# A change to a kernel

A Trainium2 kernel in raw Bass. Each change is traced through the code before it is run; then its result is given, and at the end why.

## The inputs

From the reference program:

~~~python
D_MODEL = 1024
BATCH = 1
SEQ = 256
DEPTH = 2
N_EVEN = (DEPTH + 1) // 2
N_ODD = DEPTH // 2
EPS = 1e-6
GDN_HEADS = D_MODEL // 256
GDN_DK = 128
GDN_DV = 128
GDN_CONV = 4
GDN_CHUNK = 64
SB_HEADS = D_MODEL // 128
SB_DH = 64
SB_BLOCK = 128
RET_HEADS = D_MODEL // 256
RET_DK = 256
RET_DV = 512
RET_CHUNK = 128
ROPE_BASE = 10000.0
FFN_HIDDEN = ((8 * D_MODEL // 3 + 255) // 256) * 256
GDN_QK = GDN_HEADS * GDN_DK
GDN_VW = GDN_HEADS * GDN_DV
SB_W = SB_HEADS * SB_DH
HYB_SPLITS = (GDN_QK, GDN_QK, GDN_VW, GDN_VW, GDN_HEADS, GDN_HEADS, SB_W, SB_W, SB_W)
HYB_IN = sum(HYB_SPLITS)
CONV_CH = 2 * GDN_QK + GDN_VW
MIX_W = GDN_VW + SB_W
RET_QK = RET_HEADS * RET_DK
RET_VW = RET_HEADS * RET_DV
RET_SPLITS = (RET_QK, RET_QK, RET_VW, RET_VW)
RET_IN = sum(RET_SPLITS)
MIX_WIDTH = D_MODEL
LRU_WIDTH = MIX_WIDTH // 2
LRU_BLOCKS = 8
LRU_BLOCK_DIM = LRU_WIDTH // LRU_BLOCKS
CONV_WIDTH = 4
LRU_C = 8.0
N_HEADS = 8
HEAD_DIM = (MIX_WIDTH - LRU_WIDTH) // N_HEADS
def setup_inputs(seed=0):
    out = dict(first_inputs(seed))
    for name, value in second_inputs(seed + 1).items():
        if name != "x":
            out[name + "_2"] = value
    return out
def setup_inputs(seed=0):
    import zlib
    import numpy as np
    out = dict(_drawn_inputs(seed))
    spreads = {}
    factors = {'sb_q_norm': 4.908,
     'sb_k_norm': 5.047,
     'lru_ba_2': 24.877,
     'lru_bx_2': 8.0,
     'cmp_pos_k_2': 33.556,
     'cmpk_b1_2': 50.342,
     'cmpk_b2_2': 64.0,
     'cmp_pos_v_2': 4.536,
     'cmpv_b1_2': 6.725,
     'cmpv_b2_2': 4.46,
     'gn_lru_g_2': 5.456,
     'gn_nsa_g_2': 5.116}
    for name, (base, spread) in spreads.items():
        noise = np.random.default_rng([zlib.crc32(name.encode()), seed]).standard_normal(out[name].shape)
        drawn = base * np.exp(spread * noise) if base else spread * noise
        out[name] = __import__('jax').numpy.asarray(drawn.astype(out[name].dtype))
    for name, factor in factors.items():
        out[name] = (out[name] * factor).astype(out[name].dtype)
    return out
~~~

## The kernel

This version passes the check below. Parts that the changes do not touch are left out, as marked.

~~~python
from contextlib import ExitStack
import numpy as np
import concourse.bass as bass
from concourse import mybir
F32 = mybir.dt.float32
F32R = mybir.dt.float32r
U32 = mybir.dt.uint32
ALU = mybir.AluOpType
AF = mybir.ActivationFunctionType
AX = mybir.AxisListType
P = 128
T = 256
# ... lines 13 to 20 left out
NRAW = 4
# ... lines 22 to 25 left out
UNIT = 1024
# ... lines 27 to 50 left out
class Signal:
    def __init__(self, handle):
        self.handle, self.value, self.at, self.known = handle, 0, {}, False
    def up(self, name=None):
        self.value += 1
        if name is not None:
            self.mark(name)
        return self.handle, 1
    def mark(self, name):
        if self.known:
            assert self.at[name] == self.value, (name, self.at[name], self.value)
        self.at[name] = self.value
    def __getitem__(self, name):
        return self.handle, self.at[name] if self.known else 1
    @property
    def now(self):
        assert self.value > 0
        return self.handle, self.value
class Trio:
    def __init__(self, name, make):
        self.pe, self.act, self.dve = (Signal(make(f"{name}_{e}")) for e in ("pe", "act", "dve"))
class Quiet:
    def then_inc(self, *a):
        return self
# ... lines 75 to 79 left out
class Weave:
    def __init__(self):
        self.live = []
    def add(self, strand):
        self.live.append(strand)
    def run(self, steps):
        for _ in range(steps):
            if not self.live:
                return
            g = self.live.pop(0)
            try:
                next(g)
                self.live.append(g)
            except StopIteration:
                pass
# ... lines 95 to 98 left out
    def finish(self):
        while self.live:
            self.run(1)
def in_turn(*strands):
    strands = list(strands)
    while strands:
        for g in list(strands):
            try:
                next(g)
# ... lines 108 to 114 left out
class Room:
# ... lines 116 to 127 left out
    def mark(self):
        return [s[0] for s in self.spans]
# ... lines 130 to 138 left out
def program(nc, dr, out):
    ctx = ExitStack()
    def sem(name):
        return ctx.enter_context(nc.semaphore(name))
# ... lines 143 to 165 left out
    keepm, keepr = place("keep", 1024), place("keep_r", 1024, F32R, o_keep)
    o_oh = at[0]
    ohm, ohr0 = place("oh", 1024), place("oh_r0", 1024, F32R, o_oh)
    rawm = place("raw", NRAW * UNIT)
# ... lines 170 to 175 left out
    raws = [rawm[:, i * UNIT:(i + 1) * UNIT] for i in range(NRAW)]
    ident, ones, iota, tri = (cst0[:, quarter(i)] for i in range(4))
    cact, epsc, lneps = small_v[:, 132:140], small_v[:, 140:141], small_v[:, 141:142]
    gmat = gmem.rearrange("p (t e) -> p t e", t=T)
    def bank(i, k=1):
        return PS[:, i, :] if k == 1 else PS[:, i:i + k, :]
    def top(i):
        return gmem[:, 32768 - 1024 * (i + 1):32768 - 1024 * i]
    def col(name, i=0, n=1):
        a = COL[name][0] + i
        return cols[:, a:a + n]
    def row(name, a=0, n=None):
        o, k = ROW[name]
        n = k if n is None else n
        return dr["rows"][o + a:o + a + n].partition_broadcast(P)
    def const(name, n=None):
        o, k = CST[name]
        return dr["cst"][:, o:o + (n or k)]
    units, scaled, plain, whole = [], {}, set(), set()
    BACK = list(range(NEXP - 4, NEXP)) + list(range(NEXP - 4))
    FIRST = [(m, q) for m in (2, 0, 3, 1) for q in range(4)]
# ... lines 197 to 212 stand in the diff
    units += [(dr["hyb_out"][k], UNIT) for k in HYB_OUT]
    ffn_out = [dr["ffn_out"][l].rearrange("(k p) n -> k p n", p=P) for l in range(2)]
    units += [(dr["ffn_in"][0][m], UNIT) for m in range(2 * FM)] + [(ffn_out[0][k], UNIT) for k in range(FM)]
    units += [(dr["ret_qk"][i], UNIT) for i in range(16)]
    units += [(dr["ret_a"][n][i], UNIT) for n in range(8) for i in range(4)]
    ret_out = dr["ret_w_out"][0].rearrange("(k p) n -> k p n", p=P)
    units += [(ret_out[k], UNIT) for k in range(16)]
    units += [(dr["ffn_in"][1][m], UNIT) for m in range(2 * FM)] + [(ffn_out[1][k], UNIT) for k in range(FM)]
    for l in range(2):
        units += [(dr["w_in2c"][l, i], UNIT) for i in MIX_COLS[0:8]]
        units += [(dr["w_in2a"][l][i][:, 0:280 * n], 280 * n) for i, n in enumerate((3, 3, 2))]
        whole.update(range(len(units) + 2, len(units) + 5))
        units += [(dr["w_in2c"][l, i], UNIT) for i in MIX_COLS[8:16]]
        w_out2 = dr["w_out2"][l].rearrange("(k p) n -> k p n", p=P)
        for n in range(2):
            for i in range(2):
                scaled[len(units)] = [(512 * k, 512 * k + 512, col(f"gnl{l}", 2 * i + k)) for k in range(2)]
                units.append((dr["w_out2a"][l, n, i], UNIT))
        for k in range(4, 8):
            scaled[len(units)] = [(0, UNIT, col(f"gnn{l}", k - 4))]
            units.append((w_out2[k], UNIT))
        units += [(dr["wq"][l, i], UNIT) for i in range(16)]
        units += [(dr["uv"][l][e, :, 0:1024], UNIT) for e in range(NEXP)]
        units += [(dr["uv"][l][e, :, 1024:2048], UNIT) for e in BACK]
    NU = len(units)
# ... lines 238 to 244 stand in the diff
        return wr[:, k, 0, 0:n], wr[:, k, 1, 0:n]
    class Ahead:
        def __init__(self):
            self.unit, self.next = -1, 0
        def step(self):
            self.unit += 1
        def to_split(self, step=1):
            self.unit += step
# ... lines 253 to 259 stand in the diff
    N = Trio("norm", sem)
    C = Trio("conv", sem)
    G = Trio("gdn", sem)
    K = Trio("stick", sem)
    A = Trio("ada", sem)
    R = Trio("ret", sem)
    S = Trio("nsa", sem)
    L = Trio("lru", sem)
    Q = Trio("route", sem)
    Z = Trio("spread", sem)
    trios = [W, X, N, C, G, K, A, R, S, L, Q, Z]
    raw_in = [sem(f"raw_in{i}") for i in range(NRAW)]
    aux_in = [sem(f"aux_in{i}") for i in range(NAUX)]
# ... lines 273 to 278 stand in the diff
    zeroed, kin_made = Signal(sem("zeroed")), Signal(sem("kin_made"))
    spilled = [sem(f"spilled{i}") for i in range(8)]
    back_in = [sem(f"back_in{i}") for i in range(8)]
    out_sem = sem("out_sem")
    M = Room(gmem, [(0, 32768 - 4096)])
    con = M.get(11 * 128, (11, 128))
    maskneg, sbmask, negtri, negones = (con[:, i, :] for i in range(4))
    alog, dtb, gdnn, sbq, sbk = M.get(4), M.get(4), M.get(128), M.get(64), M.get(64)
    gabw = M.get(64, (8, 8))
    hy_h = M.get(2048, (2, 1024))
    oab = hy_h
    qkv = [M.get(1024, (4, 256)) for _ in range(3)]
    gate = M.get(1024, (2, 512))
# ... lines 292 to 298 stand in the diff
    M.back(m1)
    sk_qT, sk_kT = M.get(1024, (4, 256)), M.get(1024, (4, 256))
    sk_aT = M.get(3072, (8, 384))
    sk_ta, sk_sp = (v.rearrange("p a n -> p (a n)")[:, 0:768].rearrange("p (h t) -> p h t", h=2) for v in sqkv[0:2])
    gfour = [M.get(512, (4, 128)) for _ in range(23)]
    gsq = gfour[0:4]
    ktok, vb, vnew = gfour[4:6], gfour[6:8], gfour[8:10]
    ET, LT, AT = gfour[0:2], gfour[10:12], gfour[12:14]
    NT, Dm, DT = gfour[14:16], gfour[16:18], gfour[18:20]
    qd, wT, S1 = gfour[20], gfour[21], gfour[22]
    kbe, kdec = gfour[2], gfour[3]
    Xm = ET
    gb = M.get(8 * 9)
    g_, beta, gcs, gtot, eg, ekd, be = (gb[:, 8 * i:8 * i + 8] for i in range(7))
    g3, beta3, gc3, ekd3, be3 = (v.rearrange("p (a h) -> p a h", a=2) for v in (g_, beta, gcs, ekd, be))
    nf0 = ohm
    hy_tmp = gmem[:, 0:2048].rearrange("p (a n) -> p a n", a=2)
    M = Room(gmem, [(2 * FM * 256, 32768 - 10240)])
    ff_aux = M.get(NAUX * UNIT, (NAUX, UNIT))
# ... lines 318 to 324 left out
    re_aux = M.get(NAUX * UNIT, (NAUX, UNIT))
# ... lines 326 to 334 left out
    rob = [v[:, 512 * i:512 * i + 512] for v in (keepm, ohm, crf, rcon) for i in range(2)]
# ... lines 336 to 381 left out
    keep = keepm.rearrange("p (j t) -> p j t", j=4)
# ... lines 383 to 419 left out
    for e in range(NEXP):
# ... lines 421 to 423 left out
        PACE.append(n)
        done_ += n
    def order(s):
        bg = Weave()
        s["prologue"]()
        s["first_sums"]()
        for i, (m, q) in enumerate(FIRST):
            s["modulate"](m, q)
            if i == 11:
                s["first_norm"](0)
        s["first_norm"](1)
        for p in range(6):
            for i in range(2):
                s["qkv"](p, i)
                bg.run(3)
            if p % 2:
                bg.add(s["conv"](p // 2))
        for i in range(4):
            s["gate_rows"](i)
            bg.run(3)
            if i in (1, 2):
# ... lines 445 to 465 stand in the diff
                s["add_up"](ADDED[0])
        bg.until_done(stick)
        s["hybrid_turn"](1)
        s["add_up"](ADDED[1])
        for k in HYB_OUT[0:4]:
            s["hybrid_out"](k)
            bg.run(4)
        bg.finish()
        s["hybrid_turn"](0)
        for k in HYB_OUT[4:8]:
            s["hybrid_out"](k)
        for l in range(2):
            s["ada_norm"](("ffn", l))
            if l == 0:
                bg.add(s["mods"](0))
            for m in range(FM):
                for i in range(2):
                    s["ffn_in"](l, m, i)
                bg.run(1)
            for k in range(FM):
                s["ffn_out"](l, k)
                bg.run(1)
            bg.finish()
            if l == 0:
                retention(s, bg)
        for l in range(2):
# ... lines 492 to 494 left out
            for p in range(8):
                for i in range(2):
                    s["peer_q"](l, p, i)
                    bg.run(1)
                if p == 0:
                    bg.add(routing(s, l))
            for e in range(NEXP):
                s["peer_u"](l, e)
                bg.run(PACE[e])
            bg.finish()
# ... lines 505 to 569 left out
    def retention(s, bg):
# ... lines 571 to 575 left out
        bg.add(scores)
        bg.add(s["mods"](1))
        for n in range(4):
            for i in range(4):
                s["ret_v"](n, i)
                bg.run(2)
        bg.until_done(scores)
        products = s["ret_products"]()
        for u in range(16):
            s["ret_g"](u // 4, u % 4)
            if u < 8:
                next(products)
                next(products)
            elif u == 8:
                s["ret_root"]()
            elif u < 15:
# ... lines 592 to 594 left out
            bg.run(1)
        bg.until_done(products)
        s["ret_scale"](6)
        s["ret_scale"](7)
        for k in range(16):
            s["ret_out"](k)
            if k < 2:
                s["ret_turn"](6 + k)
            if k == 8:
                bg.finish()
    def routing(s, l):
        yield from s["scan"](l)
        yield from s["router"](l, 0)
        yield from in_turn(s["spread"](l, 0), s["router"](l, 1))
        yield from s["spread"](l, 1)
    turn_banks = {("ffn", 0): (4, 6), "ret": (2, 4), ("ffn", 1): (4, 6), ("l1", 0): (6, 0), ("l1", 1): (6, 0), ("l2", 0): (4, 6)}
    def bias_of_norm(tag):
        late = xr.rearrange("p s k t -> p (s k t)")[:, 3072:4096]
        return late if tag[0] == "l2" else keepr
    def turn_bank(tag, a, g):
        return turn_banks[tag][a] + g
    norms = {"hyb": (hy_h, hy_sh, hy_aa), ("ffn", 0): (ff_h, top(1), top(2)), "ret": (re_h, top(4), top(5)),
             ("ffn", 1): (ff_h, top(7), top(8))}
    mod_rows = [(hy_sh, 0), (hy_aa, 1)] + [(top(i), 2 + i) for i in range(4)]
# ... lines 619 to 625 stand in the diff
        return top(3 + n // 2)[:, 512 * (n % 2):512 * (n % 2) + 512]
    def is_scale(n):
        return n // 2 in (2, 5)
    def tensor_program(pe):
        n_unit = [0]
        drained = {}
        def claim(*banks):
            for b in banks:
                if b in drained:
                    pe.wait_ge(*drained.pop(b))
        def mm(o, pairs, first=True, final=True, skip=False):
            for i, (a, b) in enumerate(pairs):
                ins = pe.matmul(o, a, b, start=first and i == 0, stop=final and i == len(pairs) - 1,
                                skip_group_check=skip)
            return ins
        def mm3(o, triples, first=True, final=True, skip=False):
            pairs = []
# ... lines 643 to 649 left out
        def next_unit():
            j = n_unit[0]
            n_unit[0] += 1
            pe.wait_ge(*W.dve[j])
            return (j, *halves_of(j))
        fresh = []
        def col_unit(o, src):
            j, hi, lo = next_unit()
            hi, lo = (v.rearrange("p (k n) -> p k n", k=KD) for v in (hi, lo))
            if fresh:
                early_unit(hi, lo, src, o, o).then_inc(*W.pe.up(j))
                return
            mm3(o, [(hi[:, k, :], lo[:, k, :], src[:, 0, k, :], src[:, 1, k, :])
                    for k in range(KD)]).then_inc(*W.pe.up(j))
# ... lines 664 to 673 left out
        def wide_unit(b, src):
# ... lines 675 to 677 left out
            if fresh:
                early_unit(hi, lo, src, both_[:, 0, :], both_[:, 1, :]).then_inc(*W.pe.up(j))
# ... lines 680 to 683 left out
            ins.then_inc(*W.pe.up(j))
        def row_unit(banks, src, i, of, n, kn, ku):
# ... lines 686 to 692 left out
            ins.then_inc(*W.pe.up(j))
        def out_unit(b, src, k, k0, of):
            j, hi, lo = next_unit()
            if fresh:
# ... lines 697 to 708 left out
                ins.then_inc(*W.pe.up(j))
# ... lines 710 to 715 left out
            ins.then_inc(*W.pe.up(j))
        def out_last(b, c_of, ks, sig, ready=None):
            held = [next_unit() for _ in ks]
            for a in range(2):
                for n in range(2):
                    e = slice(512 * n, 512 * n + 512)
                    for k, (j, hi, lo) in zip(ks, held):
# ... lines 723 to 725 left out
                        ins = mm3(bank(b + 2 * a + n), [(ch[:, quarter(a)], cl[:, quarter(a)], hi[:, e], lo[:, e])],
                                  False, k == ks[-1], True)
                        if (a, n) == (1, 1):
                            ins.then_inc(*W.pe.up(j))
                    if (a, n) != (1, 1):
                        ins.then_inc(*X.pe.up(("half", sig, a, n)))
        def rows_of(src):
            return lambda k: (src[:, 0, k, :], src[:, 1, k, :])
        def turn4(b, src, t0, sig):
            for j in range(4):
                ins = pe.transpose(bank(b)[:, quarter(j)], src[:, t0 + 128 * j:t0 + 128 * j + 128], ident)
            ins.then_inc(*sig)
        def prologue():
            pe.wait_ge(*X.act["cact"])
        def first_sums():
            pass
        def modulate(m, q):
# ... lines 743 to 749 stand in the diff
            pe.wait_ge(raw_in[j % NRAW], 16 * (j // NRAW + 1))
            mm(bank(b), [(bc(cact[:, 2 * q + k:2 * q + k + 1], [P, P]), raws[j % NRAW][:, k * 512:(k + 1) * 512])
                         for k in range(2)], q == 0, q == 3, True).then_inc(*W.pe.up(j))
            if q == 3:
                drained[b] = X.dve["mod", m]
# ... lines 755 to 761 stand in the diff
            pass
        def first_norm(g):
            if g == 0:
                pe.wait_ge(start_in, 16)
            else:
                busy(3, 2)
            for a in range(2):
                pe.wait_ge(*N.dve["hyb", "h", a, g])
                b = 4 + 2 * a + g
                claim(b)
                turn4(b, hy_h[:, a, :], 512 * g, N.pe.up(("hyb", "t", a, g)))
                drained[b] = N.dve["hyb", "lo", a, g]
            if g:
                fresh.append("hyb")
        def norm_turn(tag, src, diag):
            bias = bias_of_norm(tag)
            pe.wait_ge(*N.dve[tag, "bias"])
# ... lines 779 to 793 left out
        def ada_norm(tag):
            norm_turn(tag, norms[tag][0], mod_diag)
            fresh.append(tag)
# ... lines 797 to 830 left out
        def gdn():
# ... lines 832 to 845 left out
            for a in range(2):
                for c, src in enumerate((k_, v_)):
# ... lines 848 to 954 left out
        def stick():
            sq, sk, sv_ = sqkv
            yield
            for c, src in enumerate((sq, sk)):
# ... lines 959 to 966 left out
            for g0 in range(0, 8, 2):
# ... lines 968 to 979 left out
                pe.wait_ge(*K.dve["sp", g0])
# ... lines 981 to 990 left out
            for a in range(2):
                claim(2 + a)
                for hh in range(8):
                    e = slice(64 * hh, 64 * hh + 64)
                    pairs = [(sk_aT[:, hh, quarter(a)], sv_[:, 0, e])]
                    if a:
                        pairs.append((sk_aT[:, hh, 256:384], sv_[:, 1, e]))
# ... lines 998 to 1001 left out
        def hybrid_turn(g):
# ... lines 1003 to 1008 left out
            fresh.append("hyo")
        def hybrid_out(k):
# ... lines 1011 to 1014 left out
            elif k == 1:
# ... lines 1016 to 1036 left out
        def ffn_out_(l, k):
# ... lines 1038 to 1044 left out
            elif k == FM - 3:
# ... lines 1046 to 1072 left out
        def ret_products():
            pe.wait_ge(*R.dve["AT", 3])
            pe.wait_ge(*X.act["rv", 3, 1])
            for hh in range(4):
                for a in range(2):
# ... lines 1078 to 1081 left out
                    if a:
                        pairs.append((rAT[:, hh, 256:384], rv[:, 1, e]))
# ... lines 1084 to 1105 left out
        def ret_out_(k):
# ... lines 1107 to 1112 left out
            elif k == 13:
# ... lines 1114 to 1116 left out
        def mix_start(l):
            if l == 0:
# ... lines 1119 to 1125 left out
                fresh.append("x2")
            else:
                fresh.append(("l2", 0))
# ... lines 1129 to 1142 left out
        def cmp_hidden(l):
            claim(7)
            pe.wait_ge(cmp_in[l], 64)
            pe.wait_ge(*kin_made[l])
# ... lines 1147 to 1198 left out
        def att_scores(l, st):
# ... lines 1200 to 1203 left out
            pe.wait_ge(*zeroed[l, "kz"])
# ... lines 1205 to 1256 left out
        def early_half(l, a, units_):
# ... lines 1258 to 1264 left out
            for k, j, hi, lo in units_:
# ... lines 1266 to 1268 left out
                if a == 0:
                    ins.then_inc(*W.pe.up(j))
        def first_half(l, a, units_):
            for k, j, hi, lo in units_:
# ... lines 1273 to 1276 left out
                if a == 0:
                    ins.then_inc(*W.pe.up(j))
# ... lines 1279 to 1282 left out
        def mix_out(l, k):
# ... lines 1284 to 1287 left out
            elif k == 6:
# ... lines 1289 to 1294 left out
        def peer_start(l):
            fresh.append(("l1", l))
# ... lines 1297 to 1351 left out
        def peer_v(l, e):
# ... lines 1353 to 1359 left out
            if e == 0:
# ... lines 1361 to 1371 left out
                ins.then_inc(*W.pe.up(j))
# ... lines 1373 to 1379 left out
            ins.then_inc(*W.pe.up(j))
# ... lines 1381 to 1383 left out
        order({"prologue": prologue, "first_sums": first_sums, "first_norm": first_norm, "modulate": modulate, "ada_norm": ada_norm, "qkv": qkv_, "conv": conv,
               "gate_rows": gate_rows, "gab_rows": gab_rows, "stick_rows": stick_rows, "gdn": gdn, "stick_q": stick_q, "stick": stick, "add_up": add_up,
# ... lines 1386 to 1397 left out
    def scalar_program(act):
# ... lines 1399 to 1401 left out
        def split(step=1):
            for j in ahead.to_split(step):
# ... lines 1404 to 1406 left out
                act.wait_ge(raw_in[j % NRAW], 16 * (j // NRAW + 1))
                if k >= NSPLIT:
                    act.wait_ge(*W.pe[halved[k - NSPLIT]])
                hi = halves_of(j)[0]
                *first, (a, b, c) = parts_of(j)
                for a_, b_, c_ in first:
                    f(hi[:, a_:b_], raws[j % NRAW][:, a_:b_], AF.Identity, scale=c_)
                if c is None:
                    f(hi[:, a:b], raws[j % NRAW][:, a:b], AF.Copy).then_inc(*W.act.up(j))
                else:
                    f(hi[:, a:b], raws[j % NRAW][:, a:b], AF.Identity, scale=c).then_inc(*W.act.up(j))
        def done():
            return W.pe[ahead.unit]
# ... lines 1420 to 1422 left out
        def inverse_root(T_, name, v):
            act.wait_ge(*T_.dve[name, "var"])
            f(v, v, AF.Ln).then_inc(*T_.act.up())
            act.wait_ge(*T_.act.now)
# ... lines 1427 to 1438 left out
        def prologue():
            act.wait_ge(col_in, 16)
            f(cact, col("c", 0, 8), AF.Silu).then_inc(*X.act.up("cact"))
# ... lines 1442 to 1452 left out
        def row_scale(tag, v, bias, scale, diag, a):
            f(v, v, AF.Ln, scale=scale, bias=bias).then_inc(*N.act.up())
            act.wait_ge(*N.act.now)
            f(v, v, AF.Exp, scale=-0.5).then_inc(*N.act.up((tag, "root", a)))
            if diag:
                act.wait_ge(*N.act.now)
# ... lines 1459 to 1464 left out
        def modulate(m, q):
            split()
        def ada_norm(tag):
            name = {("ffn", 0): ("hyb out",), "ret": ("ffn out", 0), ("ffn", 1): ("ret out",)}[tag]
            used = {("ffn", 0): hy_tmp, "ret": ff_h, ("ffn", 1): re_tmp}[tag]
            for a in range(2):
                part = small_v[:, 4 + a:5 + a]
                for n in range(2):
                    i, e = 2 * a + n, slice(512 * n, 512 * n + 512)
                    act.wait_ge(*X.dve[(*name, i)])
                    f(used[:, a, e], x[:, a, e], AF.Square,
                      accum_out=small_v[:, i:i + 1]).then_inc(*N.act.up((tag, "sq", i)))
                    act.wait_ge(*N.act.now)
# ... lines 1478 to 1512 left out
        def gdn():
# ... lines 1514 to 1527 left out
            for i in range(4):
# ... lines 1529 to 1531 left out
                act.wait_ge(*G.act.now)
# ... lines 1533 to 1587 left out
        def add_up(m):
            pass
        def stick():
# ... lines 1591 to 1597 left out
            for c, dst in enumerate((sk_qT, sk_kT)):
# ... lines 1599 to 1601 left out
            for g0 in range(0, 8, 2):
                z = PS[:, 2:4, 0:384]
                act.wait_ge(*K.pe["z", g0])
                if g0:
                    act.wait_ge(*K.dve["sp", g0 - 2])
                f(sk_ta, z, AF.Abs).then_inc(*K.act.up())
                act.wait_ge(*K.act.now)
                f(sk_ta, sk_ta, AF.Exp, scale=-1.0).then_inc(*K.act.up())
                act.wait_ge(*K.act.now)
# ... lines 1611 to 1730 left out
        def mix_col(l, i):
# ... lines 1732 to 1740 left out
            for j in range(i - 3 if i == 15 else i - 1, i + 1):
# ... lines 1742 to 1746 left out
                elif c < 8:
                    f(gl[:, c - 4, :], src, AF.Gelu_apprx_tanh, bias=bias).then_inc(*X.act.up(("col", l, j)))
                elif c < 12:
                    f(nqT[:, c - 8, :], src, AF.Identity, bias=qb8[:, 4 * l + c - 8:4 * l + c - 7],
                      scale=0.125).then_inc(*X.act.up(("col", l, j)))
                elif c in (12, 15):
# ... lines 1753 to 1762 left out
        def cmp_hidden(l):
            act.wait_ge(*S.pe["h", l])
            for i in range(2):
# ... lines 1766 to 1769 left out
                else:
                    act.wait_ge(*zeroed[l, "hv"])
                    f(hv4[:, :, :, 0:15], bc(h.unsqueeze(2), [64, 2, 4, 15]), AF.Gelu_apprx_tanh,
                      bias=col(f"b1v{l}")[r]).then_inc(*S.act.up(("h", l, 1)))
        def cmp_out(l):
            act.wait_ge(*S.pe["kv", l])
            act.wait_ge(*zeroed[l, "kc"])
# ... lines 1777 to 1781 left out
        def lru_decay(l):
            for j, (dst, bias) in enumerate(((ra, "ba"), (ri, "bx"))):
# ... lines 1784 to 1850 left out
        def mix_out(l, k):
            if k == 4:
                split()
            elif k < 7:
# ... lines 1855 to 1889 left out
        def spread(l, a):
            act.wait_ge(*Q.dve["keep", l, a])
            for i in range(34):
                if i < 32:
# ... lines 1894 to 1896 left out
                    elif a:
# ... lines 1898 to 1901 left out
                    act.wait_ge(*Z.act.now)
# ... lines 1903 to 1918 left out
        def peer_u(l, e):
# ... lines 1920 to 1928 left out
            late.append(e)
# ... lines 1930 to 1933 left out
        def halve(l, e):
            act.wait_ge(*X.dve["w", l, e])
            if e >= 3:
                act.wait_ge(*W.pe[base_v[l] + e - 3])
# ... lines 1938 to 1951 left out
        order({"prologue": prologue, "first_sums": first_sums, "first_norm": first_norm, "modulate": modulate, "ada_norm": ada_norm, "qkv": qkv_, "conv": conv,
               "gate_rows": gate_rows, "gab_rows": gab_rows, "stick_rows": stick_rows, "gdn": gdn, "stick_q": stick_q, "stick": stick, "add_up": add_up,
# ... lines 1954 to 1965 left out
    def vector_program(dve):
# ... lines 1967 to 1975 left out
        def own(T_):
            dve.wait_ge(*T_.dve.now)
        def split(step=1):
            for j in ahead.to_split(step):
                hi, lo = halves_of(j)
                if j in whole:
                    dve.wait_ge(raw_in[j % NRAW], 16 * (j // NRAW + 1))
                    dve.wait_ge(*W.pe[halved[place_of[j] - NSPLIT]])
                    dve.tensor_copy(hi, raws[j % NRAW][:, 0:units[j][1]]).then_inc(*W.dve.up())
                    own(W)
                else:
                    dve.wait_ge(*W.act[j])
                *first, (a, b, c) = parts_of(j)
                for a_, b_, c_ in first:
                    stt(lo[:, a_:b_], raws[j % NRAW][:, a_:b_], c_, hi[:, a_:b_].bitcast(F32), ALU.mult, ALU.subtract)
                if c is None:
                    tt(lo[:, a:b], raws[j % NRAW][:, a:b], hi[:, a:b].bitcast(F32), ALU.subtract).then_inc(*W.dve.up(j))
                else:
                    stt(lo[:, a:b], raws[j % NRAW][:, a:b], c, hi[:, a:b].bitcast(F32), ALU.mult,
                        ALU.subtract).then_inc(*W.dve.up(j))
        def done():
            return W.pe[ahead.unit]
# ... lines 1998 to 2023 left out
        def softplus(T_, name, v, tmp):
# ... lines 2025 to 2045 left out
            stt(v, v, 0.0, q, ALU.max, ALU.add).then_inc(*T_.dve.up((name, "sp")))
# ... lines 2047 to 2072 left out
                ts(qb8[:, 4 * l:4 * l + 4], col(f"bin{l}", 8, 4), 0.125, None, ALU.mult).then_inc(*L.dve.up())
            softplus(L, "lam", lam8, lamt)
            own(L)
            ts(lam8, lam8, -8.0, None, ALU.mult).then_inc(*L.dve.up("lam"))
        def first_sums():
            v, t, y = (small_v[:, i:i + 2] for i in (2, 4, 0))
            dve.wait_ge(*N.act["hyb", "sq", 1])
            ts(v, v, 1.0 / D, EPS, ALU.mult, ALU.add).then_inc(*N.dve.up())
            newton(N, ("hyb", "rstd"), y, v, t)
        def modulate(m, q):
            if m == 1 and q > 1:
                ahead.step()
            else:
                split()
            if m in ADDED:
                j = ahead.unit
                dve.wait_ge(raw_in[j % NRAW], 16 * (j // NRAW + 1))
                acc = ada_acc[m]
# ... lines 2091 to 2108 stand in the diff
                    own(X)
                    stt(d, d, 1.0, hy_nm[:, 512 * (m - 2):512 * (m - 2) + 512], ALU.add,
                        ALU.mult).then_inc(*X.dve.up(("aa", m - 2)))
                    e = slice(512 * (m - 2), 512 * (m - 2) + 512)
                    own(X)
                    own(N)
                    for a in range(2):
                        stt(hy_h[:, a, e], x[:, a, e], small_v[:, a:a + 1], hy_aa[:, e], ALU.mult,
                            ALU.mult).then_inc(*N.dve.up())
                if m in (0, 1):
                    e = slice(512 * m, 512 * m + 512)
                    own(X)
                    own(N)
                    for a in range(2):
                        tt(hy_h[:, a, e], hy_h[:, a, e], hy_sh[:, e], ALU.add).then_inc(*N.dve.up(("hyb", "h", a, m)))
                if m == 1:
# ... lines 2125 to 2130 stand in the diff
            tmp = sk_aT.rearrange("p h t -> p (h t)")[:, 0:1024]
            dve.wait_ge(hyb_in, 112)
            stt(sbq, sbq, 0.125, sbk, ALU.mult, ALU.mult).then_inc(*K.dve.up())
            dve.wait_ge(*K.act["sq", 0])
            dve.tensor_reduce(small_v[:, 44:60], tmp.rearrange("p (h e) -> p h e", e=64), AX.X,
                              ALU.add).then_inc(*K.dve.up(("ss", 0)))
        def first_norm(g):
            for a in range(2):
                lo_of("hyb", xr, a, g, 4 + 2 * a + g)
        def ada_norm(tag):
            norm_lo(tag)
            if tag == ("ffn", 0):
                zero(ff_b, [P, 2, 512]).then_inc(*A.dve.up(("zero", 0)))
            if tag == "ret":
                zero(re_b, [P, 2, 512]).then_inc(*A.dve.up(("zero", 1)))
            split(0)
        def qkv_(p, i):
# ... lines 2148 to 2294 left out
        def stick():
# ... lines 2296 to 2311 left out
            for c, dst in enumerate((sk_qT, sk_kT)):
# ... lines 2313 to 2322 left out
            for g0 in range(0, 8, 2):
# ... lines 2324 to 2330 left out
                for c in (0, 2):
                    tt(dg[:, :, c, :], dg[:, :, c, :], mk, ALU.mult).then_inc(*K.dve.up(("sp", g0) if c else None))
# ... lines 2333 to 2348 left out
        def residual(name, gt, tmp, tag=None):
            ahead.step()
            for a in range(2):
                for n in range(2):
# ... lines 2353 to 2360 left out
                    if tag:
                        if i == 0 and A.dve.value:
                            dve.wait_ge(*A.dve.now)
# ... lines 2364 to 2370 left out
        def hybrid_out(k):
            if k == 3:
                residual("hyb out", top(0), hy_tmp, ("ffn", 0))
            elif k == 2:
# ... lines 2375 to 2379 left out
        def mods(part):
            own_b, acc = bias_of[part], acc_of[part]
# ... lines 2382 to 2389 left out
            for n in MOD_PARTS[part]:
                i = n % 2
                for q in range(4):
# ... lines 2393 to 2399 left out
                    for k in range(2):
                        if q + k:
                            own(A)
                        stt(acc[:, i, :], slot_[:, k * 512:(k + 1) * 512], cact[:, 2 * q + k:2 * q + k + 1],
                            own_b[:, i, :] if q + k == 0 else acc[:, i, :], ALU.mult,
# ... lines 2405 to 2428 left out
        def ffn_out_(l, k):
# ... lines 2430 to 2435 left out
            elif k == FM - 2:
# ... lines 2437 to 2492 left out
        def ret_out_(k):
            if k < 14:
                split()
            elif k == 14:
# ... lines 2497 to 2521 left out
        def mix_conv(l, m):
            d = xc[:, m, :]
            dve.wait_ge(*X.act["col", l, 2 + m])
            dve.wait_ge(*zeroed[l, "pad"])
# ... lines 2526 to 2574 left out
        def cmp_scores(l):
            e = csc[:, :, :, 0:15]
            mx, sm_, inv = (cmx[:, i] for i in range(3))
            dve.wait_ge(*zeroed[l, "pad"])
# ... lines 2579 to 2658 left out
        def mix_out(l, k):
            if k == 4:
                split()
            elif k == 5:
# ... lines 2663 to 2727 left out
        def top16(heads, rows_of):
            for h in heads:
                pair = rows_of(h)
                at_ = [Q.dve.now, Q.dve.now]
                for step in range(5):
                    if step == 3:
                        yield
                    for r, (vals, v16, i16_) in enumerate(pair):
# ... lines 2736 to 2738 left out
                        elif step in (1, 4):
# ... lines 2740 to 2744 left out
                        at_[r] = Q.dve.now
# ... lines 2746 to 2819 left out
        def spread(l, a):
            dve.wait_ge(*Q.dve["keep", l, a])
            for i in range(34):
                if i < 32:
# ... lines 2824 to 2826 left out
                    elif a:
                        dve.wait_ge(*Z.pe[l, 0, 30 + i])
                    elif g:
# ... lines 2830 to 2864 left out
        def peer_v(l, e):
# ... lines 2866 to 2872 left out
            elif e + 1 < NEXP:
# ... lines 2874 to 2876 left out
        order({"prologue": prologue, "first_sums": first_sums, "first_norm": first_norm, "modulate": modulate, "ada_norm": ada_norm, "qkv": qkv_, "conv": conv,
               "gate_rows": gate_rows, "gab_rows": gab_rows, "stick_rows": stick_rows, "gdn": gdn, "stick_q": stick_q, "stick": stick, "add_up": add_up,
               "hybrid_turn": hybrid_turn, "hybrid_out": hybrid_out, "mods": mods, "ffn_in": ffn_in,
               "ffn_out": ffn_out_, "ret_qk": ret_qk, "ret_scores": ret_scores, "ret_v": ret_v,
               "ret_products": ret_products, "ret_g": ret_g, "ret_root": ret_root, "ret_scale": ret_scale, "ret_turn": ret_turn, "ret_out": ret_out_,
               "mix_start": mix_start, "mix_col": mix_col, "mix_rows": mix_rows, "mix_conv": mix_conv,
               "cmp_hidden": cmp_hidden, "cmp_out": cmp_out, "cmp_scores": cmp_scores, "cmp_turn": cmp_turn,
               "cmp_values": cmp_values, "lru_gates": lru_gates, "lru_decay": lru_decay, "lru_powers": lru_powers,
               "lru_input": lru_input, "lru_scan": lru_scan, "lru_y": lru_y, "lru_lo": lru_lo, "lru_norm": lru_norm,
               "att_scores": att_scores, "att_exp": att_exp, "att_turn": att_turn, "att_values": att_values,
               "mix_out_a": mix_out_a, "mix_sum_a": mix_sum_a, "nsa_turn": nsa_turn, "mix_half": mix_half, "mix_out": mix_out,
               "layer_norm": layer_norm, "peer_start": peer_start, "peer_q": peer_q, "scan": scan,
               "router": router, "spread": spread, "peer_u": peer_u, "peer_turn": peer_turn, "peer_v": peer_v,
               "peer_end": peer_end})
    def sync_program(sp):
        n_load = [0]
        def load():
            j = n_load[0]
            n_load[0] += 1
            if j >= NU:
# ... lines 2897 to 2903 stand in the diff
            if e >= NEXP:
                return
            if e == 4:
                sp.wait_ge(*Z.dve["g", l, 1, 31])
            if e >= 8:
                sp.wait_ge(*X.dve["c", l, e - 8])
            sp.wait_ge(*spills(l, BACK[e]))
            sp.dma_start(gel[e % 8], gs[BACK[e]]).then_inc(back_in[e % 8], 16)
        for j in range(NRAW):
            load()
        for j in range(NU):
            for l in range(2):
                if j == base_v[l] - NEXP - 9:
                    sp.wait_ge(*N.dve[("l1", l), "x", 1])
                    sp.dma_start(xs, xmem).then_inc(xs_out[l], 16)
                if j == base_v[l] - 1:
                    for e in range(4, 8):
# ... lines 2921 to 2924 left out
        for a in range(2):
            sp.wait_ge(*N.dve[("l2", 1), "x", a])
            sp.dma_start(out[128 * a:128 * a + 128, :], x[:, a, :]).then_inc(out_sem, 16)
        sp.wait_ge(out_sem, 32)
    def pool_program(pool):
        def load(dst, src, s):
            pool.dma_start(dst, src).then_inc(s, 16)
        load(cols, dr["cols"], col_in)
        load(cst0, dr["cst"][:, 0:512], start_in)
        load(x, dr["x"].rearrange("(a p) n -> p a n", p=P), x_in)
        load(hy_sh, row("ada_b0", 0, 1024), sh_in)
        load(hy_aa, row("ada_b0", 1024, 1024), sh_in)
        load(hy_nm, row("nm0"), sh_in)
        pool.wait_ge(*W.pe[15])
        o = CST["maskneg"][0]
        load(con, dr["cst"][:, o:o + 11 * 128].rearrange("p (a b) -> p a b", a=11), hyb_in)
        load(gabw, dr["gabw"], hyb_in)
        for v, name in ((alog, "alog"), (dtb, "dtb"), (gdnn, "gdnn"), (sbq, "sbq"), (sbk, "sbk")):
            load(v, row(name), hyb_in)
# ... lines 2944 to 2949 stand in the diff
                if n - MOD_PARTS[part][0] >= 2:
                    pool.wait_ge(*A.dve["bias", n - 2])
                else:
                    pool.wait_ge(*A.dve["zero", part])
                of, m = MODS[n]
                o = ROW[f"ada_b{of}"][0] + 512 * m
                load(bias_of[part][0:1, n % 2, :], dr["rows"][o:o + 512].unsqueeze(0), bias_in[n % 2])
                for q in range(4):
                    u = 4 * n + q
                    if u - 4 * MOD_PARTS[part][0] >= NAUX:
                        pool.wait_ge(*A.dve["aux", u - NAUX])
                    load(aux_of[part][:, u % NAUX, :], dr["ada_w"][of, m, q], aux_in[u % NAUX])
        pool.wait_ge(*N.pe["hyo", "t", 1, 0])
        pool.wait_ge(*K.act["o", 1])
        pool.wait_ge(*X.dve["hyb out", 3])
        aux(0)
        pool.wait_ge(*X.dve["ffn out", 0, 3])
        o = CST["cos"][0]
        load(rcon, dr["cst"][:, o:o + 1536], ret_in)
        aux(1)
        for l in range(2):
# ... lines 2971 to 2974 left out
            load(w1, dr["cmp_w1"][l].rearrange("p l i n -> p l (i n)"), cmp_in[l])
            load(w2, dr["cmp_w2"][l], cmp_in[l])
            load(b2v, row(f"b2v{l}"), cmp_in[l])
            o = CST["cmpb"][0]
            load(ccon, dr["cst"][:, o:o + 246], cmp_in[l])
            pool.memset(kin, 0.0).then_inc(*zeroed.up((l, "kin")))
            pool.memset(lcb[:, :, 0:3], 0.0).then_inc(*zeroed.up())
            pool.memset(cscm, 0.0).then_inc(*zeroed.up((l, "pad")))
            pool.memset(kcT, 0.0).then_inc(*zeroed.up((l, "kc")))
            pool.memset(hvm, 0.0).then_inc(*zeroed.up((l, "hv")))
            for g in range(2):
                pool.wait_ge(*zeroed.now)
                pool.memset(kz[64 - 64 * g:128 - 64 * g, g], 0.0).then_inc(*zeroed.up((l, "kz") if g else None))
            load(wab, dr["lru_w"][l].rearrange("m p n -> p m n"), lru_in[l])
            pool.wait_ge(*X.act["col", l, 1])
            pool.wait_ge(*zeroed[l, "hv"])
            for i, (src, pos) in enumerate(((0, "posk"), (1, "posv"))):
                for g in range(2):
                    r = slice(64 * g, 64 * g + 64)
                    k4 = kv[r, src, :].rearrange("p (c l) -> p l c", l=16)
                    for half in range(2):
                        pb = bc(col(f"{pos}{l}", 16 * half, 16)[r].unsqueeze(2), [64, 16, 15])
                        if i + g + half:
                            pool.wait_ge(*kin_made.now)
                        pool.tensor_tensor(kin[r, i, 16 * half:16 * half + 16, 15 * g:15 * g + 15],
                                           k4[:, :, half:half + 15], pb,
                                           ALU.add).then_inc(*kin_made.up(l if i + g + half == 3 else None))
            load(alr[:, 0:3072], const("alibi0", 3072), att_in[l])
            load(ident_r, const("ident"), att_in[l])
            load(btok, row(f"btok{l}"), att_in[l])
            if l:
                pool.wait_ge(*N.dve[("l2", 0), "x", 1])
            load(l1g, row(f"l1g{l}"), ln1_in[l])
            load(l1b, row(f"l1b{l}"), ln1_in[l])
            pool.wait_ge(*N.dve[("l1", l), "h", 1, 1])
            load(skT, dr["subk"][l].rearrange("c p k -> p c k"), sub_in[l])
            load(i16, const("iota16"), sub_in[l])
            pool.wait_ge(*Z.dve["g", l, 1, 31])
            pool.wait_ge(*W.pe[base_v[l] - 1])
            pool.wait_ge(xs_out[l], 16)
            load(xrf[:, 0:2048], xs, ln2_in[l])
            load(l2g, row(f"l2g{l}"), ln2_in[l])
            load(l2b, row(f"l2b{l}"), ln2_in[l])
# ... lines 3018 to 3024 stand in the diff
        @block.sync
        def _(eng):
            sync_program(eng)
        @block.scalar
        def _(eng):
            scalar_program(eng)
        @block.vector
        def _(eng):
            vector_program(eng)
        @block.gpsimd
        def _(eng):
            pool_program(eng)
        @block.tensor
        def _(eng):
            tensor_program(eng)
def constants():
    c = np.zeros((P, N_CST), np.float32)
# ... lines 3042 to 3056 left out
        same = (i[:, None] // (2 * s)) == (i[None, :] // (2 * s))
# ... lines 3058 to 3093 left out
def arrays_of(inp):
# ... lines 3095 to 3117 left out
    order = np.concatenate([np.arange(1024), q, kc, ks, kw, vc, vs, vw, 2304 + np.arange(24)])
# ... lines 3119 to 3123 left out
    for l in range(2):
# ... lines 3125 to 3133 left out
        for j, n in enumerate("kv"):
# ... lines 3135 to 3143 left out
        for j, n in enumerate(("lru_wa_2", "lru_wx_2")):
# ... lines 3145 to 3156 left out
    ada = inp["ada_w"].reshape(2, 4, 2, P, 12, 512).transpose(0, 4, 1, 3, 2, 5).reshape(2, 12, 4, P, UNIT)
    hw, rw = inp["hyb_w_in"][0], inp["ret_w_in"][0]
    ffn_in = np.stack([col_units(inp["ffn_w_in"][l]) for l in range(2)])
    ffn_in = ffn_in.reshape(2, 2, FM, P, UNIT).transpose(0, 2, 1, 3, 4).reshape(2, 2 * FM, P, UNIT)
    return {
        "x": inp["x"][0], "ada_w": ada, "hyb_qkv": col_units(hw[:, 0:1536]),
        "hyb_a": np.stack([row_units(hw[:, a:a + 512], 2) for a in (1536, 2056, 2568, 3080)]),
# ... lines 3164 to 3177 left out
def kernel(**inputs):
# ... lines 3179 to 3181 left out
    arrays, dr = {}, {}
    for name, a in arrays_of({k: np.asarray(v) for k, v in inputs.items()}).items():
        arrays[f"in_{name}"] = np.ascontiguousarray(a)
        dr[name] = nc.dram_tensor(f"in_{name}", a.shape, F32, kind="ExternalInput").ap()
    out = nc.dram_tensor("out_0", (T, D), F32, kind="ExternalOutput").ap()
    program(nc, dr, out)
    r = _run(nc, [arrays], core_ids=[0])
    return r.results[0]["out_0"].reshape(1, T, D)
~~~

## The check

Each version is built for the chip and then run in the instruction-level simulator with its race detector on. The run must end, and the outputs must be finite and agree with the reference within bounds. A version can fail by a data race, a semaphore race, a deadlock, NaN or inf, wrong values, a read of memory that it has not written, or a refusal by the build. The simulator fills memory that was never written with NaN and refuses most reads of bytes that still belong to an earlier tile.

## Change 1, to the kernel above

~~~diff
--- before.py
+++ after.py
@@ -197,16 +197,21 @@
     SECOND = [(m, q) for m in (4, 5) for q in range(4)]
     THIRD = [(m + i, q) for m in (6, 8) for q in range(4) for i in range(2)]
     ADDED = (7, 9)
-    added = set()
+    POOLED = (4, 5)
+    added, pooled_units = set(), set()
     def add_plain(blocks):
         for m, q in blocks:
-            (added if m in ADDED else plain).add(len(units))
+            (added if m in ADDED else pooled_units if m in POOLED else plain).add(len(units))
             units.append((dr["ada_w"][0, m, q], UNIT))
     add_plain(FIRST)
     units += [(dr["hyb_qkv"][i], UNIT) for i in range(12)]
     units += [(dr["hyb_a"][0][i], UNIT) for i in range(4)]
-    add_plain(SECOND)
-    units += [(dr["hyb_a"][c][i], UNIT) for c in range(1, 4) for i in range(4)]
+    pool_unit = {}
+    for r_ in range(12):
+        units.append((dr["hyb_a"][1 + r_ // 4][r_ % 4], UNIT))
+        if r_ < len(SECOND):
+            pool_unit[SECOND[r_]] = len(units)
+            add_plain(SECOND[r_:r_ + 1])
     add_plain(THIRD)
     HYB_OUT = (4, 5, 6, 7, 0, 1, 2, 3)
     NEAR = len(units)
@@ -238,7 +243,7 @@
     base_v = [NU - 3 * NEXP - 43, NU - NEXP]
     def parts_of(j):
         return scaled.get(j, [(0, units[j][1], None)])
-    halved = [j for j in range(NU) if j not in plain | added]
+    halved = [j for j in range(NU) if j not in plain | added | pooled_units]
     place_of = {j: k for k, j in enumerate(halved)}
     def halves_of(j):
         n, k = units[j][1], place_of[j] % NSPLIT
@@ -253,7 +258,7 @@
             far = 2 if self.unit < NEAR else NSPLIT - 1
             while self.next <= min(self.unit + far, NU - 1):
                 self.next += 1
-                if self.next - 1 not in plain | added:
+                if self.next - 1 not in plain | added | pooled_units:
                     yield self.next - 1
     W = Trio("unit", sem)
     X = Trio("main", sem)
@@ -273,6 +278,7 @@
     bias_in = [sem("bias_in0"), sem("bias_in1")]
     start_in, hyb_in, sh_in, rows_in = sem("start_in"), sem("hyb_in"), sem("sh_in"), sem("rows_in")
     col_in, x_in = sem("col_in"), sem("x_in")
+    summed = Signal(sem("summed"))
     mod_in, nm1_in, ret_in = sem("mod_in"), sem("nm1_in"), sem("ret_in")
     cmp_in, lru_in, att_in, ln1_in, sub_in, ln2_in, xs_out = (
         [sem(f"{n}{l}") for l in range(2)] for n in ("cmp_in", "lru_in", "att_in", "ln1_in", "sub_in", "ln2_in", "xs_out"))
@@ -292,7 +298,7 @@
     sqkv = [M.get(1024, (2, 512)) for _ in range(3)]
     gab = M.get(16, (2, 8))
     gabT = M.get(256)[0:8]
-    ada_acc = {m: keepm[:, 512 * i:512 * i + 512] for i, m in enumerate(ADDED)}
+    ada_acc = {m: keepm[:, 512 * i:512 * i + 512] for ms in (ADDED, POOLED) for i, m in enumerate(ms)}
     m1 = M.mark()
     hy_sh, hy_aa, hy_nm = M.get(D), M.get(D), M.get(D)
     hy_cb = [M.get(4 * 259, (4, 259)) for _ in range(3)]
@@ -445,21 +451,21 @@
                 s["gab_rows"](i - 1)
         bg.finish()
         bg.add(s["gdn"]())
-        for i, (m, q) in enumerate(SECOND):
-            if i > 1:
-                bg.run(3)
-            s["modulate"](m, q)
         stick = s["stick"]()
         for c in range(3):
             for i in range(4):
                 s["stick_rows"](c, i)
-                bg.run(3)
+                bg.run(5)
+                if 4 * c + i < len(SECOND):
+                    s["modulate"](*SECOND[4 * c + i])
             if c == 0:
                 s["stick_q"]()
             if c == 1:
                 bg.add(stick)
         for i, (m, q) in enumerate(THIRD):
             s["modulate"](m, q)
+            if i in (0, 2):
+                s["add_up"](POOLED[i // 2])
             if i % 2:
                 bg.run(6)
             if i == 11:
@@ -619,7 +625,7 @@
     def mod_dst(m):
         return mod_rows[m // 2][0][:, 512 * (m % 2):512 * (m % 2) + 512]
     def mod_bank(m):
-        return FIRST.index((m, 0)) // 4 % 2 if m < 4 else m % 2
+        return FIRST.index((m, 0)) // 4 % 2 if m < 4 else m % 2 if m not in POOLED else 1
     MODS = [(0, 10), (0, 11)] + [(1, m) for m in range(12)]
     MOD_PARTS = [range(8), range(8, 14)]
     def ada_dst(n):
@@ -743,7 +749,7 @@
             j = n_unit[0]
             n_unit[0] += 1
             b = mod_bank(m)
-            if m in ADDED:
+            if m in ADDED + POOLED:
                 return
             if q == 0:
                 claim(b)
@@ -755,7 +761,7 @@
         def add_up(m):
             b = mod_bank(m)
             claim(b)
-            pe.wait_ge(*X.dve["acc", m])
+            pe.wait_ge(*(summed["acc", m] if m in POOLED else X.dve["acc", m]))
             mm(bank(b), [(ones, ada_acc[m])]).then_inc(*X.pe.up(("added", m)))
             drained[b] = X.dve["mod", m]
         def stick_q():
@@ -2091,18 +2097,17 @@
                 for k in range(2):
                     r, c = raws[j % NRAW][:, k * 512:(k + 1) * 512], cact[:, 2 * q + k:2 * q + k + 1]
                     if q + k == 0:
+                        dve.wait_ge(*X.pe["added", POOLED[ADDED.index(m)]])
                         ts(acc, r, c, None, ALU.mult).then_inc(*X.dve.up())
                     else:
                         own(X)
                         stt(acc, r, c, acc, ALU.mult, ALU.add).then_inc(*X.dve.up(("used", j) if k else None))
                 if q == 3:
                     X.dve.mark(("acc", m))
-            elif q == 3:
+            elif q == 3 and m not in POOLED:
                 d = mod_dst(m)
                 if m == 2:
                     dve.wait_ge(sh_in, 48)
-                if m == 4:
-                    dve.wait_ge(mod_in, 48)
                 dve.wait_ge(*done())
                 tt(d, d, bank(mod_bank(m)), ALU.add).then_inc(*X.dve.up(("mod", m)))
                 if m in (2, 3):
@@ -2125,6 +2130,8 @@
                     split(0)
         def add_up(m):
             d = mod_dst(m)
+            if m == POOLED[0]:
+                dve.wait_ge(mod_in, 48)
             dve.wait_ge(*X.pe["added", m])
             tt(d, d, bank(mod_bank(m)), ALU.add).then_inc(*X.dve.up(("mod", m)))
         def stick_q():
@@ -2897,7 +2904,7 @@
                 return
             if j >= NRAW:
                 k = j - NRAW
-                sp.wait_ge(*(X.dve["used", k] if k in added else (W.pe if k in plain else W.dve)[k]))
+                sp.wait_ge(*(X.dve["used", k] if k in added else summed["used", k] if k in pooled_units else (W.pe if k in plain else W.dve)[k]))
             src, n = units[j]
             sp.dma_start(raws[j % NRAW][:, 0:n], src).then_inc(raw_in[j % NRAW], 16)
         def reload(l, e):
@@ -2944,6 +2951,21 @@
         for i in range(3):
             load(top(i), row("ada_b0", 1024 * (2 + i), 1024), mod_in)
         load(nf0, row("nf0"), rows_in)
+        pool.wait_ge(*X.act["cact"])
+        for m, q in SECOND:
+            j, acc = pool_unit[m, q], ada_acc[m]
+            pool.wait_ge(raw_in[j % NRAW], 16 * (j // NRAW + 1))
+            for k in range(2):
+                r, c = raws[j % NRAW][:, k * 512:(k + 1) * 512], cact[:, 2 * q + k:2 * q + k + 1]
+                if q + k == 0:
+                    pool.tensor_scalar(acc, r, c, None, ALU.mult).then_inc(*summed.up())
+                else:
+                    pool.wait_ge(*summed.now)
+                    pool.tensor_scalar(r, r, c, None, ALU.mult).then_inc(*summed.up())
+                    pool.wait_ge(*summed.now)
+                    pool.tensor_tensor(acc, acc, r, ALU.add).then_inc(*summed.up(("used", j) if k else None))
+            if q == 3:
+                summed.mark(("acc", m))
         def aux(part):
             load(top(5 if part == 0 else 8), row("nm1" if part == 0 else "nf1"), nm1_in)
             for n in MOD_PARTS[part]:
@@ -3018,7 +3040,7 @@
     programs = (sync_program, scalar_program, vector_program, pool_program, tensor_program)
     for run in programs:
         run(Quiet())
-    for s in [zeroed, kin_made] + [e for t in trios for e in (t.pe, t.act, t.dve)]:
+    for s in [zeroed, kin_made, summed] + [e for t in trios for e in (t.pe, t.act, t.dve)]:
         s.value, s.known = 0, True
     with ctx:
         block = ctx.enter_context(nc.Block())
~~~

### Trace

1. The diff, hunk by hunk.
   - Units: the eight m=4,5 units are interleaved with `hyb_a` chunks 1 and 2; new `POOLED`, `pooled_units`, `pool_unit`.
   - `halved` and `Ahead.to_split` exclude `pooled_units`.
   - New semaphore `summed`.
   - `ada_acc` also maps 4 and 5 onto the two halves of `keepm`.
   - `order`: `modulate` of SECOND moves into the `stick_rows` loop with `bg.run(5)`; `add_up(4)` and `add_up(5)` follow THIRD items 0 and 2.
   - `mod_bank` gives bank 1 for 4 and 5.
   - PE: `modulate` returns early for POOLED, and `add_up` waits on `summed`.
   - DVE: a new wait before ADDED's first write; the m=4,5 evacuation moves to `add_up` with the `mod_in` wait.
   - Sync: the reuse wait for pooled units.
   - Pool: a new accumulate loop that writes `ada_acc` and rewrites `raws`.
   - `summed` joins the reset list.

2. Unit numbers. FIRST is 0..15, qkv 16..27, `hyb_a[0]` 28..31. In the loop r_=0 appends row unit 32, then `pool_unit[SECOND[r_]] = len(units)` gives 33 before `add_plain` appends it. Middle r_=4: row 40, pooled 41, which is (5,0). r_=7: row 46, pooled 47. Rows 8..11 are 48..51 and THIRD is 52..67. `order` calls `stick_rows(c, i)` and then `modulate(*SECOND[4 * c + i])` while the index is below 8: the same sequence. PE still runs `n_unit[0] += 1` before `if m in ADDED + POOLED: return`; ACT runs `split()`; DVE runs `split()` for m=4,5. All three counters stay aligned.

3. Does any wait name a PE mark that no longer exists? `modulate` on PE no longer does `W.pe.up(j)` for pooled j. Sync picks `summed["used", k] if k in pooled_units`; `halved` excludes them; the DVE `done()` sits under `elif q == 3 and m not in POOLED`. `stick_q` now runs when `ahead.unit` is 39, a pooled unit, so a `done()` there would have no mark. The DVE body of `stick_q` is printed and waits on `hyb_in` and `K.act["sq", 0]` only. The ACT body is left out; nothing printed shows a `done()` there.

4. Raw slots. Pooled units 33, 35, ..., 47 use slots 1, 3, 1, 3. For j=33 Pool waits `raw_in[1]` for 16*(8+1)=144; for 47 it waits `raw_in[3]` for 16*12=192. Load 37 waits `summed["used", 33]`, load 51 waits `summed["used", 47]`. Could a later load push `raw_in[1]` past 144 early? Load 37 is gated on Pool's last use of 33, so each value belongs to one DMA. The Trainium skill (DMA: Bandwidth & Descriptors) warns that two DMAs in flight on one semaphore can blur the count; here each slot has only one in flight.

5. Pool arithmetic, m=4. q=0,k=0: `tensor_scalar(acc, r, c, None, ALU.mult)` gives summed 1. k=1: wait 1, scale `r` in place, 2; wait 2, `acc + r`, 3, marked `("used", 33)`. Each later q adds 4, so q=1 ends at 7 and q=3 at 15, and `summed.mark(("acc", m))` gives 15. m=5 runs 16 to 30. Every dependent pair has a wait on `summed.now`. At q=1,k=0 the in-place product waits 3 and the add waits 4. At the first m=5 instruction there is no wait, but it writes the other half of `keepm` from a fresh raw unit. No same-engine reliance on program order remains.

6. Does anyone else read or write those raw bytes? ACT and DVE splits skip `pooled_units`, PE returned early, and the reload DMA waits for the final add, whose mark follows a chain over both halves. Closed by `summed["used", k] if k in pooled_units`.

7. Operand legality. Pool touches `rawm`, `keepm` and `small_v` only, all SBUF; no PSUM. `cact` is a [P,1] column per call, written by ACT under `X.act.up("cact")`, and Pool waits `X.act["cact"]`. Pool already issues `tensor_tensor(..., ALU.add)` in the kin code. The multiply-add that DVE does in one `stt` is spelled as two plain instructions. Dtypes are fp32, shapes [P,512].

8. `keepm` over time. Any earlier users before unit 33 would lie in left-out lines. What is printed: load 33 waits `W.dve[29]` and Pool waited `W.pe[15]`, so FIRST has passed. Whether `conv`, still in the weave near unit 29, touches `keepm` is not printed; its printed buffers are `hy_cb` and `qkv`. `gdn` already overlapped ADDED's use of `keepm` in THIRD. The next writers are printed: DVE m=7 waits `X.pe["added", POOLED[ADDED.index(m)]]`, which is added 4, and m=9 waits added 5. PE's mark is on its matmul, so the read of `acc` is complete.

9. PSUM bank 1. After THIRD item 0, PE `add_up(4)`: `claim(1)`, wait summed 15, matmul into bank 1, `drained[1] = X.dve["mod", 4]`. After item 2, `add_up(5)` claims bank 1 and waits for DVE's mod 4. At i=11 `add_up(7)` has 7%2=1 and waits mod 5. Meanwhile m=6 is accumulating in bank 0 over items 0, 2, 4, 6. With the old `m % 2`, m=4 would have landed in bank 0 in the middle of that group; the new value avoids it.

10. Does the DVE or PE order deadlock? DVE: `modulate(6,0)`, `add_up(4)`, then `modulate(7,0)` which waits added 4. PE: matmul (6,0), `add_up(4)`; it needs raw 52, whose load needs `W.dve[48]`, done by DVE while stepping row 46 onward. `add_up(5)` needs pooled 47, whose load needs `summed["used", 43]`. Load 46 before it needs `W.dve[42]`, produced in DVE's rows phase. (9,0) at i=9 waits added 5 from i=2. Pool waits only on `raw_in` and `cact` in this loop, so no path returns to it. Pool's later `aux(0)` waits follow the loop and concern later stages.

11. `mod_in`. Three loads of `top(0..2)` total 48. The wait moves to DVE `add_up(4)`, which comes before every other DVE add to `top`: m=5 at i=2, m=6 at i=6, and m=7, m=8 and m=9 later. mod 4 goes to `mod_rows[2]`, which is `top(0)`, first half. Bias plus sum is unchanged.

12. Two-pass marks. `summed` is in the reset list, so value 0 and `known` hold in the second pass; `mark` asserts equal values, and 15 and 30 repeat. Sync runs before Pool in the first pass, where `__getitem__` returns 1. No KeyError for "used" 33..47, all odd, all marked.

13. Pacing. Before, `gdn` got 18 steps during SECOND and 36 during rows; now it gets 60 during rows, 40 before `bg.add(stick)` against 42. Early `gdn` steps now share time with `stick_rows` chunk 0. The banks of both are left out. `stick_q` scratch `sk_aT` overlies `hy_nm` and part of `hy_cb`; `bg.finish()` ends conv in every engine's order before the rows, and DVE's split of unit 38, which PE needs for row 3, comes after it. No conflict is visible.

14. Weighing. No certain fault was met. Lesser doubts are the unseen banks of early `gdn`, the unseen ACT `stick_q` and any unseen early use of `keepm`. The riskiest new access is Pool's in-place rewrite of the raw slot and its sum in `keepm`; it is closed by `summed["used", k]` at the reload and by the DVE wait on `X.pe["added", ...]`. The forecast is that the run ends with matching values.

Verdict before the run: it passes the check (chance of passing: 82 in 100).

### Result

The version passed the check. It also gave the right result on a Trainium2 chip.

## Why change 1 passed

A near version failed with a data race:

~~~text
RaceCondition: Single-core race (core 0)
WRITE(raw_67) without proper synchronization with prior op WRITE(raw_67) that updates raw_in3 to 144, but this WRITE only waited on raw_in3 >= 128. Both are SDMA packets (numbered per (queue, engine) ring, over the whole run, in the order their producers registered them): prior is packets on HWDGE queue of SP (qSPDynamicHW) engines 0,1,2,3,4,5,6,7,8,9,10,11,12,13,14,15 (#35 on engine 0); current is packets on HWDGE queue of SP (qSPDynamicHW) engines 0,1,2,3,4,5,6,7,8,9,10,11,12,13,14,15 (#39 on engine 0): same ring (engine 0), but no packet from #35 up to (not including) #39 carries DMB or WB, [cut]
[cut]
~~~

From that version to this one:

~~~diff
--- before.py
+++ after.py
@@ -459,6 +459,4 @@
                 if 4 * c + i < len(SECOND):
                     s["modulate"](*SECOND[4 * c + i])
-                if (c, i) in ((2, 0), (2, 3)):
-                    s["add_up"](POOLED[i // 3])
             if c == 0:
                 s["stick_q"]()
@@ -467,4 +465,6 @@
         for i, (m, q) in enumerate(THIRD):
             s["modulate"](m, q)
+            if i in (0, 2):
+                s["add_up"](POOLED[i // 2])
             if i % 2:
                 bg.run(6)
@@ -626,5 +626,5 @@
         return mod_rows[m // 2][0][:, 512 * (m % 2):512 * (m % 2) + 512]
     def mod_bank(m):
-        return FIRST.index((m, 0)) // 4 % 2 if m < 4 else m % 2
+        return FIRST.index((m, 0)) // 4 % 2 if m < 4 else m % 2 if m not in POOLED else 1
     MODS = [(0, 10), (0, 11)] + [(1, m) for m in range(12)]
     MOD_PARTS = [range(8), range(8, 14)]
@@ -3041,5 +3041,5 @@
     for run in programs:
         run(Quiet())
-    for s in [zeroed, kin_made] + [e for t in trios for e in (t.pe, t.act, t.dve)]:
+    for s in [zeroed, kin_made, summed] + [e for t in trios for e in (t.pe, t.act, t.dve)]:
         s.value, s.known = 0, True
     with ctx:
~~~

The easiest place to break is the two-pass bookkeeping of the new semaphore. `__getitem__` returns `self.at[name] if self.known else 1`, and only `for s in [zeroed, kin_made, summed]` with `s.value, s.known = 0, True` makes the second pass emit real values. With it, load 39 waits for `summed["used", 35]`, value 7. Pool reaches 7 only after it has waited for `raw_in[3]` at 144 and finished both adds of unit 35.

The near version lacked `summed` in that list, so the emitted wait for load 39 was `summed` at 1. Pool reaches 1 on unit 33, in slot 1, which says nothing about slot 3. The message fits: the prior write takes `raw_in3` to 144, which is unit 35 (16*(35//4+1)), and the next write of that slot knew only 128, unit 31. The rule comes from the message: for two writes of one slot, the later DMA's issue must be ordered behind the earlier one's completion; the skill says the same ring does not order two DMAs.

The missing reset would also have left Pool counting on from 30, so its first `summed.now` would ask for 31 after one increment. That stall is traced.

Two other risks close in code: Pool's chain waits on `summed.now` at each dependent step, and DVE waits for `X.pe["added", ...]` before it overwrites `keepm`.

The trace in hindsight. Step 13 is false in one count: it gives every `bg.run` step to `gdn`, but after `bg.add(stick)` the weave alternates the two strands, so of the last 20 steps (12 before the change) `gdn` gets half while both are live. Step 10's "Pool waits only on `raw_in` and `cact` in this loop" leaves out the waits on `summed.now`, which Pool's own earlier instructions satisfy. Neither slip changes the verdict. Step 12 decided it: `summed` is in the reset list, and the marks 15 and 30 repeat in the second pass. Steps 4 and 6 add the reload gating, which the near version lost. Recounted and equal: pooled units 33 to 47, slots 1 and 3, `raw_in` 144 and 192, marks 3, 7 and 15, and 60 background steps against 54.

Steps 3, 8 and 13 leaned on left-out lines: ACT's `stick_q`, any early users of `keepm`, and the banks of early `gdn`. In step 8, "`gdn` already overlapped ADDED's use of `keepm`" cannot be confirmed from the printed code. The simulator pass shows no such conflict in this schedule, and the chip run gave the right result.

To carry over. When a change adds a counted semaphore to a kernel built in a dry pass and a real pass, check that it joins the list that resets the count and turns placeholder waits of 1 into real values. Then check that each buffer-reuse wait names a value reached only after that slot's own use.
